# A change to a kernel

A Trainium2 kernel in raw Bass. Each change is traced through the code before it is run; then its result is given, and at the end why.

## The inputs

From the reference program:

~~~python
D_MODEL = 2048
BATCH = 1
SEQ = 256
DEPTH = 1
POOL_WIDTH = D_MODEL // 2
POOL_WINDOWS = (2, 4, 8, 16)
POOL_GROUP = POOL_WIDTH // len(POOL_WINDOWS)
LRU_WIDTH = D_MODEL // 2
LRU_HEADS = 8
LRU_HEAD_DIM = LRU_WIDTH // LRU_HEADS
CONV_WIDTH = 4
LRU_C = 8.0
MIX_WIDTH = POOL_WIDTH + LRU_WIDTH
IN_PROJ_WIDTH = POOL_WIDTH + 2 * LRU_WIDTH
PEER_HEADS = 8
PEER_N_KEYS = 128
PEER_N_EXPERTS = PEER_N_KEYS * PEER_N_KEYS
PEER_D_KEY = 256
PEER_HALF = PEER_D_KEY // 2
PEER_TOPK = 16
PEER_CHUNK = 128
EPS = 1e-6
CHUNK = 64
Q_BLOCK = 128
SB_HEADS = 8
SB_HEAD_DIM = 128
D_SB = SB_HEADS * SB_HEAD_DIM
D_CONV = D_MODEL // 2
CONV_WIDTH_2 = 31
D_FF = 4 * D_MODEL
IN_SPLITS = (D_SB, D_SB, D_SB, D_CONV, D_CONV, D_MODEL, D_MODEL)
D_IN = sum(IN_SPLITS)
_drawn_inputs = setup_inputs
def setup_inputs(seed=0):
    out = dict(first_inputs(seed))
    for name, value in second_inputs(seed + 1).items():
        if name != "x":
            out[name + "_2"] = value
    return out
def setup_inputs(seed=0):
    import zlib
    import numpy as np
    out = dict(_drawn_inputs(seed))
    spreads = {}
    factors = {'pool_b': 3.428,
     'gate_a_b': 22.026,
     'gate_x_b': 21.4,
     'g_pre_mix_2': 3.081,
     'g_conv_ln_2': 46.533,
     'b_conv_ln_2': 44.447,
     'g_post_mix_2': 10.321,
     'g_pre_mlp_2': 32.573,
     'g_post_mlp_2': 62.31,
     'b_in_2': 4.02,
     'b_dw_2': 5.443}
    for name, (base, spread) in spreads.items():
        noise = np.random.default_rng([zlib.crc32(name.encode()), seed]).standard_normal(out[name].shape)
        drawn = base * np.exp(spread * noise) if base else spread * noise
        out[name] = __import__('jax').numpy.asarray(drawn.astype(out[name].dtype))
    for name, factor in factors.items():
        out[name] = (out[name] * factor).astype(out[name].dtype)
    return out
~~~

## The kernel

This version passes the check below. Parts that the changes do not touch are left out, as marked.

~~~python
from contextlib import ExitStack
import concourse.bass as bass
from concourse import mybir
from concourse.alu_op_type import AluOpType as ALU
F32 = mybir.dt.float32
F32R = mybir.dt.float32r
BF16 = mybir.dt.bfloat16
U32 = mybir.dt.uint32
ACT = mybir.ActivationFunctionType
AX = mybir.AxisListType
T = 256
NRAW = 8
NW = 7
# ... lines 14 to 18 left out
COL0 = {}
NCOL = 0
for _n, _c in COLS:
    COL0[_n] = NCOL
    NCOL += _c
CI, CTRI, CONE, CIOTA, CRC, CEND = 0, 128, 256, 384, 512, 576
N = 544
LX, PL, GT, OT, WQ = 0, 8, 16, 24, 40
KEPT = 8
UB = [56 + 16 * c for c in range(KEPT)] + [56 + 32 * c for c in range(KEPT, 8)]
# ... lines 29 to 36 stand in the diff
POOL_G = (3, 2, 1, 0)
def stage_of(u):
# ... lines 39 to 57 left out
    if u < MG:
        return "sg", (u - SG) // 2, (u - SG) % 2
    if u < YO:
# ... lines 61 to 69 stand in the diff
        HALVES += [(_u + _n, _p) for _p in range(2) for _n in range(GROUPS[_u])]
    elif _u not in INSIDE:
        HALVES += [(_u, 0), (_u, 1)]
NH = len(HALVES)
# ... lines 74 to 80 stand in the diff
for _u in range(N):
    _n[_u in SCALE_V] += STAGE[_u][0] in ("lx", "pl", "gt", "wq", "u", "gb", "ga", "qkv", "sg")
    SCALED.append(_n[_u in SCALE_V])
TSQ = []
# ... lines 85 to 92 left out
MIX_POOL = (4, 7)
MIX_DVE = [n for n in range(len(MIX)) if n not in MIX_POOL]
# ... lines 95 to 108 stand in the diff
BETA_AT = {13: (0,), 15: (1,), 17: (2,), 18: (3,)}
SCAN_AT = {16: (0,), 17: (1,), 18: (2, 3), 19: (4, 5), 20: (6, 7)}
GATES_AT = {5: (0, 1), 6: (2,), 7: (3, 4), 8: (5, 6), 9: (7,)}
# ... lines 112 to 117 stand in the diff
        return (0, range(4)) if u == VB[0] - 1 else None
    if u == VB[0]:
# ... lines 120 to 125 stand in the diff
    if _u >= WQ + 6 and _u % 2 == 0:
# ... lines 127 to 143 left out
def build(nc, ins, out):
    ctx = ExitStack()
    with ctx:
        def sb(name, shape, dt=F32):
            return ctx.enter_context(nc.sbuf_tensor(name, shape, dt))
        def ps(name):
            return ctx.enter_context(nc.psum_tensor(name, [128, 512], F32))
        def sem(name):
            return ctx.enter_context(nc.semaphore(name))
        def region(nbytes, name, *layouts):
            out = {}
            for layout in layouts:
                with ExitStack() as c:
                    for n, shape, dt in layout:
                        out[n] = c.enter_context(nc.sbuf_tensor(n, shape, dt))
            sb(name, [128, nbytes // 4])
            return out
# ... lines 161 to 167 stand in the diff
                    [("zb_pad0", [128, 24, T], F32), ("S1", [128, 8, T], F32)],
# ... lines 169 to 199 left out
        col = sb("col", [128, NCOL])
        sp4 = sb("sp4", [128, 3, 8])
        rtok = sp4[:, 0, 0:2]
        gpp, warm = sb("gpp", [128, 16]), sb("warm", [128, 1])
        io16 = sb("io16", [128, 256], BF16)
        R1, R2, R3 = (sb(f"R{i}", [128, T]) for i in range(3))
        acc, tQ = [sb(f"acc{i}", [128, T]) for i in range(2)], [sb(f"tQ{i}", [128, T]) for i in range(2)]
        tcol = sb("tcol", [128, 2])
        tA = [sb(f"tA{i}", [128, T]) for i in range(3)]
        tS = [sb(f"tS{i}", [128, T]) for i in range(4)]
        GB = [ps(f"G{i}") for i in range(4)]
# ... lines 211 to 216 stand in the diff
        XC, rg, ig, sqx, U1, U2 = (rr[n] for n in ("XC", "rg", "ig", "sqx", "U1", "U2"))
        XL, UP, upab = [rr["XL0"], rr["XL1"]], [rr["UP0"], rr["UP1"]], [ry["upa"], ry["upb"]]
        Vk, Ik, If, tpf, sm, mr = rr["Vk"], rr["Ik"], rr["If"], rr["tpf"], rr["sm"], [rr["mr0"], rr["mr1"]]
        eqs, fxs, cd = [rr["eq0"], rr["eq1"]], [rr["fx0"], rr["fx1"]], [rr["cd0"], rr["cd1"]]
# ... lines 221 to 226 stand in the diff
        SGS, SGC = rr["SGS"], rr["SGC"]
        def C(name, i=0):
            return col[:, COL0[name] + i:COL0[name] + i + 1]
        def over(r, n):
            return r[:, :].unsqueeze(1).broadcast_to([128, n, T])
        s_raw = [sem(f"s_raw{i}") for i in range(NRAW)]
# ... lines 233 to 238 left out
        s_hr = [sem("s_hr0"), sem("s_hr1")]
        s_gc, s_out = sem("s_gc"), sem("s_out")
        s_hi, s_lo, s_mm, s_low, s_join, s_scl, s_scv = (
            sem(n) for n in ("s_hi", "s_lo", "s_mm", "s_low", "s_join", "s_scl", "s_scv"))
        s_zxh, s_zx, s_zph, s_zp, s_zgh, s_zg, s_zhh, s_zh, s_zah, s_za = (
            sem(n) for n in ("s_zxh", "s_zx", "s_zph", "s_zp", "s_zgh", "s_zg", "s_zhh", "s_zh", "s_zah", "s_za"))
# ... lines 245 to 252 stand in the diff
        s_xa = sem("s_xa")
        s_key, s_top, s_route, s_cand, s_ctop, s_if, s_dga, s_eq, s_ifx, s_pkd, s_sel = (
            sem(n) for n in ("s_key", "s_top", "s_route", "s_cand", "s_ctop", "s_if", "s_dga", "s_eq", "s_ifx", "s_pkd", "s_sel"))
        s_sfs, s_sfe, s_sfn = sem("s_sfs"), sem("s_sfe"), sem("s_sfn")
        s_ag, s_gta, s_vea, s_ved, s_vtp, s_vad = (
            sem(n) for n in ("s_ag", "s_gta", "s_vea", "s_ved", "s_vtp", "s_vad"))
        s_xg, s_nfp, s_nfd, s_rc, s_xs = (
            sem(n) for n in ("s_xg", "s_nfp", "s_nfd", "s_rc", "s_xs"))
        s_ucp, s_sgl, s_glu, s_dw, s_qkv, s_vtm, s_vt, s_qk, s_zt, s_spx, s_spm1, s_trm, s_tri, s_ex, s_avm, s_av = (
            sem(n) for n in ("s_ucp", "s_sgl", "s_glu", "s_dw", "s_qkv", "s_vtm", "s_vt", "s_qk", "s_zt", "s_spx", "s_spm1", "s_trm", "s_tri", "s_ex", "s_avm", "s_av"))
        s_sig, s_lns, s_lnu, s_lnc, s_lnq, s_lnt, s_lnx, s_sgm, s_sil = (
# ... lines 264 to 271 stand in the diff
            if st == "lx":
                return ins["w_in"][8 + i, p], ZA, ks
            if st == "pl":
                return ins["w_in"][2 * POOL_G[i // 2] + i % 2, p], ZA, ks
# ... lines 276 to 293 left out
            if st == "sg":
                return ins["w_in2"][40 + 16 * c + i, p], ZA, ks
            if st == "mg":
                return ins["w_sc"][i, p], ZB, ks
            if st == "yo":
# ... lines 299 to 305 stand in the diff
            return b + 1 - sum(BANK[w] < b for w in NARROW)
# ... lines 307 to 311 left out
        def done(u, p=1):
            return POS[u][p] + 1
        xcut = (0, 1, 4, 8, 12, 16)
        VM = [(MB[0], MB[1]), (GB[0], GB[1]), (GB[2], GB[3]), (MB[2], MB[3])]
        def by_token(q, h):
# ... lines 317 to 322 stand in the diff
        def sync_program(sp_):
            def piece(i):
                sp_.dma_start(X[:, xcut[i]:xcut[i + 1], :], ins["xT"][:, xcut[i]:xcut[i + 1], :]).then_inc(s_x[i], 16)
            piece(0)
            sp_.dma_start(col[:, 0:16], ins["cols"][:, 0:16]).then_inc(s_g1, 16)
            for h, (u, p) in enumerate(HALVES):
                if h in (1, 3, 4, 6):
                    piece((1, 3, 4, 6).index(h) + 1)
# ... lines 331 to 344 stand in the diff
            def operand_ready(u, k):
                st, i, c = STAGE[u]
                if u == LX:
                    pe.wait_ge(s_zx, k + 1)
                elif u == OT and k < 8:
                    pe.wait_ge(s_zp, OUT_ORDER.index(k) + 1)
# ... lines 351 to 358 left out
                elif u == MG:
                    pe.wait_ge(s_zc, k - 7)
                elif u == YO:
# ... lines 362 to 369 stand in the diff
                if b >= 4:
                    pe.wait_ge(s_join, b - 3)
                if BANK[F0] <= b < BANK[F0] + 4:
                    pe.wait_ge(s_vad, 4 if b % 4 < 2 else 6)
            def high(u, p, k, G, first):
                w = hi[POS[u][p] % NW][:, k % 8, :]
                Z = weights(u, p)[1]
# ... lines 377 to 393 left out
            def half(u, p):
# ... lines 395 to 399 left out
                ks = list(enumerate(weights(u, p)[2]))
# ... lines 401 to 412 left out
            def expert_half(u, p):
# ... lines 414 to 420 left out
                whi = hi[POS[u][p] % NW][:, :, :].rearrange("p (q k) f -> p q k f", k=2)
                wlo = lo[POS[u][p] % NRAW][:, :, :].rearrange("p (q k) f -> p q k f", k=2)
                for x in range(2):
                    for h, G in enumerate(VM[q]):
                        zhi, zlo = (ZB[:, 2 * n + x, at:at + 128] for at in (128 * h, 256 + 128 * h))
                        pe.matmul(G[:, :], zhi, whi[:, :, x, :], start=c == 0 and n == 0 and x == 0, stop=False, skip_group_check=True)
                        pe.matmul(G[:, :], zhi, wlo[:, :, x, :], start=False, stop=False, skip_group_check=True)
# ... lines 428 to 433 stand in the diff
                for i in range(4 * q, 4 * q + 4):
                    for h in range(2):
                        at = 128 * (i % 4)
                        t = pe.transpose(by_feature(i)[:, 128 * h:128 * h + 128], by_token(q, h)[:, at:at + 128], ident)
# ... lines 438 to 484 left out
            def scores(i):
                M, S = MB[(14 + i) % 4], tS[TSQ[WQ + i] % 4]
# ... lines 487 to 497 left out
            def attention(a, step):
                h0 = 2 * a
                if step == 0:
# ... lines 501 to 503 left out
                    for h in (h0, h0 + 1):
                        for b in range(2):
                            at = 256 * (h - h0) + 128 * b
                            t = pe.transpose(MB[0][:, at:at + 128], qkv[:, h % 4, 2, 128 * b:128 * b + 128], ident)
                    t.then_inc(s_vtm, 1)
                    for n in range(2):
                        M, q, k = MB[1 + n], qkv[:, (h0 + n) % 4, 0, :], qkv[:, (h0 + n) % 4, 1, :]
# ... lines 511 to 515 left out
                        pe.matmul(M[:, 256:384], k[:, 128:256], q[:, 128:256], start=True, stop=True,
                                  skip_group_check=True).then_inc(s_qk, 1)
                if step == 1:
                    pe.wait_ge(s_spm1, a + 1)
                    pe.wait_ge(s_vt, a + 1)
                    for n in range(2):
                        M, S = MB[(3, 0)[n]], sp[a % 2]
                        pe.matmul(M[:, 0:256], tri, S[:, n, 0:256], start=True, stop=False, skip_group_check=True)
                        pe.matmul(M[:, 128:256], ones, S[:, n, 256:384], start=False, stop=True, skip_group_check=True)
                        pe.matmul(M[:, 256:384], tri, S[:, n, 256:384], start=True, stop=True,
                                  skip_group_check=True).then_inc(s_trm, 1)
                if step == 2:
                    pe.wait_ge(s_ex, a + 1)
                    pe.wait_ge(s_zt, 2 * a + 1)
                    M, Z = MB[1], zs[a % 2]
                    for n in range(2):
                        v = VT[:, (h0 + n) % 4, :]
                        pe.matmul(M[:, 256 * n:256 * n + 256], v[:, 0:128], Z[:, n, 0:256], start=True, stop=False,
                                  skip_group_check=True)
# ... lines 535 to 564 stand in the diff
            for u in range(N + 1):
                if u == M0:
                    total(0, acc[0], tQ[1], (s_acc, 59), (s_sqr, 64)).then_inc(s_mean, 1)
                    bank_free(BANK[M0])
                    weights_ready(POS[M0][0])
                    for n in range(11):
# ... lines 571 to 583 stand in the diff
                if u in range(V_LAST + 4, F0, 4):
                    expert_turn((u - V_LAST) // 4 - 1)
                if u == 3:
                    pe.wait_ge(s_con, 32)
                    total(0, tQ[0], tQ[1], (s_fs, 3), (s_fs, 6)).then_inc(s_mean, 1)
# ... lines 589 to 604 left out
                if u == SG + 20:
                    total(2, R1, None, (s_lns, 7)).then_inc(s_mean, 1)
                if u == SG + 24:
# ... lines 608 to 613 stand in the diff
                halves = []
# ... lines 615 to 654 left out
        def scalar_program(act):
# ... lines 656 to 667 left out
            def evac(u, part):
# ... lines 669 to 738 left out
                if u == M0 - 1 and part == 1:
                    G = GB[BANK[u] % 4][:, 0:256]
# ... lines 741 to 746 left out
                    for r in (MB[3][:, 0:256], R2[:, :]):
                        act.activation(r, MB[0][:, 0:256], ACT.Sqrt, scale=1.0 / 2048, bias=C("eps")).then_inc(s_root, 1)
                    post_mix()
                if u == M0 - 1 and part == 2:
# ... lines 751 to 779 stand in the diff
                        act.wait_ge(s_pmp, 2 * MIX_POOL.index(n) + 2)
                    else:
                        act.wait_ge(s_pmd, 2 * MIX_DVE.index(n) + 2)
                    act.activation(ZA[:, a:b, 0:256], mixed(n), ACT.Copy).then_inc(s_zrh, 1)
                    if n == 6:
                        prep(2 * M0 + 6)
            def gate_split(c, pairs):
                for n in pairs:
                    if c:
# ... lines 789 to 794 stand in the diff
                act.activation(by_token(q, 0), VM[q][0][:, :], ACT.Copy).then_inc(s_vea, 1)
            def expert_sum(i):
                act.wait_ge(s_vad, i // 2 + 1)
                if i >= 2:
                    act.wait_ge(s_acc, 2 * i + 12)
# ... lines 800 to 806 left out
            def gates(j):
                M = MB[(j + 1) % 4]
# ... lines 809 to 865 left out
            def squares(i):
                act.activation(sqx[:, 4 * i:4 * i + 4, :], X[:, 4 * i:4 * i + 4, :], ACT.Square).then_inc(s_sqx, 1)
            squares(0)
            squares(1)
            for u in range(N + 1):
                if u == F0:
                    expert_out(3)
# ... lines 873 to 883 stand in the diff
                    clear_g(u - WQ - 3)
                if u == 0:
                    squares(2)
                    squares(3)
# ... lines 888 to 975 left out
                if u == M0 + 10:
                    for n in range(4):
                        if n == 3:
                            act.wait_ge(s_rsd, 5)
# ... lines 980 to 985 stand in the diff
                dve.wait_ge(s_hi, h + 1)
                dve.tensor_tensor(lo[r][:, :, :], raw[r][:, :].rearrange("p (k n) -> p k n", k=8),
                                  hi[w][:, :, :].bitcast(F32), ALU.subtract).then_inc(s_lo, 1)
            def join(u, dst, n=0):
                b = BANK[u] + n
                dve.wait_ge(s_low, low_of(b))
                dve.tensor_tensor(dst, GB[b % 4][:, 0:256], tA[b % 3][:, :], ALU.add).then_inc(s_join, 1)
            def scale(u, b, R):
# ... lines 994 to 1019 left out
            def evac(u, part):
# ... lines 1021 to 1079 left out
                if u == M0 - 1 and part == 1:
                    prep(2 * M0 + 5)
                if st == "yo" and i < 15 and part == 1:
                    join(u, Y[:, i, :])
                if u == M0 - 1 and part == 1:
# ... lines 1085 to 1111 stand in the diff
                    dve.wait_ge(s_zrh, n + 1)
                    dve.tensor_tensor(ZA[:, a:b, 256:512], mixed(n), ZA[:, a:b, 0:256].bitcast(F32),
                                      ALU.subtract).then_inc(s_zr, 1)
                dve.wait_ge(s_root, 6)
# ... lines 1116 to 1167 left out
            def top16(srcs, vals, idxs, width, sem_, at, last):
                R = [mr[t][:, 0:width] for t in range(2)]
# ... lines 1170 to 1263 left out
            def softmax(t, step):
# ... lines 1265 to 1268 left out
                else:
                    dve.wait_ge(s_sfe, t + 1)
                    dve.tensor_reduce(sm[:, t, 0:8], g3, AX.X, ALU.add).then_inc(s_sfn, 1)
                    dve.wait_ge(s_sfn, 3 * t + 1)
                    dve.reciprocal(sm[:, t, 0:8], sm[:, t, 0:8]).then_inc(s_sfn, 1)
# ... lines 1274 to 1279 stand in the diff
            def expert_add(n):
                x = X[:, 2 * n:2 * n + 2, :].rearrange("p k t -> p (k t)")
# ... lines 1282 to 1340 left out
            for u in range(N + 1):
# ... lines 1342 to 1344 left out
                    expert_out(3)
# ... lines 1346 to 1351 stand in the diff
                    q = 3 if u == F0 else (u - V_LAST - 5) // 4
# ... lines 1353 to 1482 left out
                if u == M0 + 18:
                    dve.wait_ge(s_mean, 8)
                    dve.tensor_scalar(R3[:, :], MB[2][:, 0:256], 1.0 / 2048, C("eps"), ALU.mult, ALU.add).then_inc(s_rn, 1)
                    dve.tensor_tensor(R2[:, :], R2[:, :], R2[:, :], ALU.mult).then_inc(s_rn, 1)
                    dve.wait_ge(s_rn, 2)
                    dve.tensor_tensor(R3[:, :], R3[:, :], R2[:, :], ALU.mult).then_inc(s_rn, 1)
# ... lines 1489 to 1509 stand in the diff
                pool.tensor_tensor(b, b, R[:, :], ALU.mult).then_inc(s_scl, 1)
            def evac(u, part):
                st, i, c = STAGE[u]
# ... lines 1513 to 1537 left out
                if st == "yo" and part == 1 and 0 < i < 15:
# ... lines 1539 to 1541 left out
                    pool.tensor_tensor(acc[0][:, :], acc[0][:, :], tQ[(i - 1) % 2][:, :], ALU.add).then_inc(s_acc, 1)
                if u == M0 - 1 and part == 1:
                    pool.wait_ge(s_root, 7)
                    for n in MIX_POOL:
                        a, e = MIX[n]
# ... lines 1547 to 1564 stand in the diff
                if c < 2:
# ... lines 1566 to 1591 left out
            for u in range(N + 1):
# ... lines 1593 to 1621 left out
                for c in range(KEPT):
                    first, step = (VB[c - 1] + 4, 2) if c else (VB[0] - 6, 1)
# ... lines 1624 to 1639 left out
                if M0 + 5 <= u < M0 + 8:
                    n = u - M0 - 5
# ... lines 1642 to 1654 stand in the diff
            sync_program(e)
# ... lines 1656 to 1667 left out
def _gemm(w):
    K, N = w.shape
# ... lines 1670 to 1680 left out
    before = (i[:, None] < i[None, :]).astype(f)
# ... lines 1682 to 1729 left out
~~~

## The check

Each version is built for the chip and then run in the instruction-level simulator with its race detector on. The run must end, and the outputs must be finite and agree with the reference within bounds. A version can fail by a data race, a semaphore race, a deadlock, NaN or inf, wrong values, a read of memory that it has not written, or a refusal by the build. The simulator fills memory that was never written with NaN and refuses most reads of bytes that still belong to an earlier tile.

## Change 1, to the kernel above

~~~diff
--- before.py
+++ after.py
@@ -29,8 +29,8 @@
 VB = [56 + 16 * KEPT + 16 * c for c in range(KEPT)] + [b + 16 for b in UB[KEPT:]]
 F0, SG, MG, YO = 312, 352, 384, 400
 M0 = 416
-UPB = [M0 + 32 * c for c in range(4)]
-DNB = [M0 + 16 + 32 * c for c in range(4)]
+UPB = [M0 + 16 * c for c in range(4)]
+DNB = [M0 + 64 + 16 * c for c in range(4)]
 GROUPS = {LX: 3, F0: 2, M0: 3}
 INSIDE = [g + n for g, c in GROUPS.items() for n in range(1, c)]
 OUT_ORDER = (6, 7, 4, 5, 2, 3, 0, 1)
@@ -61,9 +61,10 @@
         return "mg", u - MG, 0
     if u < M0:
         return "yo", u - YO, 0
-    c, j = divmod(u - M0, 32)
-    return ("up", j, c) if j < 16 else ("dn", j - 16, c)
+    c, j = divmod(u - M0, 16)
+    return ("up", j, c) if c < 4 else ("dn", j, c - 4)
 STAGE = [stage_of(u) for u in range(N)]
+BY_TOKEN = [st in ("v", "dn") for st, i, c in STAGE]
 HALVES = []
 for _u in range(N):
     if _u in GROUPS:
@@ -74,7 +75,7 @@
 POS = [[0, 0] for _ in range(N)]
 for _h, (_u, _p) in enumerate(HALVES):
     POS[_u][_p] = _h
-BANK = [u + max(0, min(u, YO) - MG) - max(0, min(u, F0) - VB[0]) for u in range(N + 1)]
+BANK = [u + max(0, min(u, YO) - MG) - sum(BY_TOKEN[:u]) for u in range(N + 1)]
 SCALE_V = list(range(OT)) + list(range(UB[0], VB[0])) + list(range(F0, MG))
 SCALED = []
 _n = [0, 0]
@@ -95,14 +96,11 @@
 MIX_OF = [n for n, (a, b) in enumerate(MIX) for _ in range(a, b)]
 def evacuated_at(u):
     held = {0: 4, 1: 4, 2: 4, 3: 5, WQ: WQ + 2, F0: F0 + 3, F0 + 1: F0 + 3, M0: M0 + 3, M0 + 1: M0 + 3, M0 + 2: M0 + 4}
-    return [w for w in range(max(0, u - 3), min(u, N)) if held.get(w, w + 1) == u and STAGE[w][0] != "v"]
+    return [w for w in range(max(0, u - 3), min(u, N)) if held.get(w, w + 1) == u and not BY_TOKEN[w]]
 def split_ahead(u):
     return [h for h in ((6,) if u == 0 else (2 * u + 5, 2 * u + 6)) if h < NH]
-NARROW = (M0 - 1, N - 1)
-PHASED = [19, OT + 1, MG, YO + 1, M0 + 3, M0 + 5, M0 + 17, M0 + 19] + [
-    u for c in range(1, 4) for u in (UPB[c], DNB[c] + 1)]
-OUT_E, OUT_D, OUT_P = (0, 1, 2), (3, 4, 5), (6, 7)
-OUT_PAIRS = (6, 3, 4, 5, 7)
+NARROW = (M0 - 1,)
+PHASED = [19, OT + 1, MG, YO + 1, M0 + 3, M0 + 5]
 ROUTE_AT = {61: ((0, 0),), 62: ((1, 0), (2, 0), (3, 0)), 63: ((0, 1), (1, 1)), 64: ((2, 1), (3, 1), (0, 2)),
             65: ((1, 2), (2, 2), (3, 2)), 66: ((0, 3),), 67: ((1, 3), (2, 3), (3, 3))}
 INPUT_AT = {9: (0, 1, 2), 11: (3,)}
@@ -112,6 +110,7 @@
 SPLIT_X = {0: (0,), 3: (1, 2), 7: (3,), 11: (4, 5)}
 TAIL_END = [7, 13, 18, 22]
 V_LAST = VB[KEPT - 1]
+D_LAST = DNB[3]
 SUMS_AT = {V_LAST + 4 * q + 5 + n: t for q in range(3) for n, t in enumerate(((4 * q, 4 * q + 1), (4 * q + 2,), (4 * q + 3,)))}
 def gates_split_at(u):
     if u < VB[0]:
@@ -120,6 +119,10 @@
         return 0, range(4, 8)
     c, n = divmod(u - VB[0] + 3, 16)
     return (c, (2 * n, 2 * n + 1)) if n < 4 and 0 < c < KEPT else None
+def up_split_at(u):
+    c, n = divmod(u - DNB[0] + 3, 16)
+    return (c, (2 * n, 2 * n + 1)) if n < 4 and 0 < c < 4 else None
+LAST_ORDER = [(p, h) for h in range(2) for p in range(4)] + [(p, h) for p in range(4, 8) for h in range(2)]
 ROUNDS = [(t, h) for h in range(8) for t in range(2)]
 TOP_AT, CAND_AT = {}, {}
 for _u in range(WQ + 4, WQ + 22):
@@ -161,7 +164,9 @@
         wts = [region(4096, f"wts{i}", [(f"raw{i}", [128, HALF], F32)], [(f"lo{i}", [128, 8, 128], F32R)]) for i in range(NRAW)]
         raw, lo = [wts[i][f"raw{i}"] for i in range(NRAW)], [wts[i][f"lo{i}"] for i in range(NRAW)]
         hi = [sb(f"hi{i}", [128, 8, 128], F32R) for i in range(NW)]
-        ZA = sb("ZA", [128, 16, 512], F32R)
+        za = region(32768, "za_mem", [("ZA", [128, 16, 512], F32R)],
+                    [("grow", [128, 2048], F32), ("sqt", [128, 8], F32), ("base", [128, 2], F32)])
+        ZA, grow, sqt, base = za["ZA"], za["grow"], za["sqt"], za["base"]
         X = sb("X", [128, 16, T])
         zb = region(32768, "zb_mem",
                     [("ZB", [128, 16, 512], F32R)],
@@ -211,6 +216,7 @@
         MB = [ps(f"M{i}") for i in range(4)]
         scr = nc.dram_tensor("g_scratch", [128 * 128 * T, 1], F32, kind="Internal").ap()
         hscr = nc.dram_tensor("h_scratch", [KEPT - 2, 128, 16 * T], F32, kind="Internal").ap()
+        row = nc.dram_tensor("row_scratch", [16, 128], F32, kind="Internal").ap()
         ident, tri, ones, iota = (con[:, c:c + 128] for c in (CI, CTRI, CONE, CIOTA))
         iota16 = con[:, CIOTA:CIOTA + 16]
         ZB, Y, S1, O, CV, A1, Gc = zb["ZB"], ry["Y"], zb["S1"], ry["O"], ry["CV"], rr["A1"], rr["Gc"]
@@ -221,6 +227,7 @@
         TS, TP, selb, sel = zb["TS"], zb["TP"], zb["selb"], zb["sel"]
         zero, IXF, IDX = zb["zero"], zb["IXF"], zb["IDX"]
         HB = [Y, A1]
+        UP_KEPT = [None, U1, U2, Y]
         qkv, VT, neg = zb["qkv"], zb["VT"], zb["neg"]
         zs, sp = [zb["zs0"], zb["zs1"]], [zb["sp0"], zb["sp1"]]
         UC = [rr[f"UC{i}"] for i in range(5)]
@@ -245,8 +252,7 @@
         s_zih, s_zi, s_zoh, s_zo, s_zch, s_zc, s_zmh, s_zm, s_zrh, s_zr, s_zfh, s_zf = (
             sem(n) for n in ("s_zih", "s_zi", "s_zoh", "s_zo", "s_zch", "s_zc", "s_zmh", "s_zm", "s_zrh", "s_zr", "s_zfh", "s_zf"))
         s_mean, s_root, s_rcp, s_sqr, s_acc = (sem(n) for n in ("s_mean", "s_root", "s_rcp", "s_sqr", "s_acc"))
-        s_fo, s_pad, s_gpp, s_sqx, s_fs = (
-            sem(n) for n in ("s_fo", "s_pad", "s_gpp", "s_sqx", "s_fs"))
+        s_pad, s_gpp, s_sqx, s_fs = (sem(n) for n in ("s_pad", "s_gpp", "s_sqx", "s_fs"))
         s_spa, s_spd, s_cv, s_gate, s_sg, s_dec, s_sq, s_b0, s_b1, s_scan, s_gel, s_gm = (
             sem(n) for n in ("s_spa", "s_spd", "s_cv", "s_gate", "s_sg", "s_dec", "s_sq", "s_b0", "s_b1", "s_scan", "s_gel", "s_gm"))
         s_tail, s_pmm, s_pd = sem("s_tail"), sem("s_pmm"), sem("s_pd")
@@ -264,8 +270,8 @@
             sem(n) for n in ("s_sig", "s_lns", "s_lnu", "s_lnc", "s_lnq", "s_lnt", "s_lnx", "s_sgm", "s_sil"))
         s_mg, s_u, s_yg, s_pmd, s_pmp, s_rsd, s_rsp, s_rsq, s_rss, s_rn = (
             sem(n) for n in ("s_mg", "s_u", "s_yg", "s_pmd", "s_pmp", "s_rsd", "s_rsp", "s_rsq", "s_rss", "s_rn"))
-        s_rl, s_dy, s_yd, s_last, s_fm, s_fd, s_fp = (
-            sem(n) for n in ("s_rl", "s_dy", "s_yd", "s_last", "s_fm", "s_fd", "s_fp"))
+        s_rl, s_row, s_yd, s_base, s_yh, s_last, s_fd = (
+            sem(n) for n in ("s_rl", "s_row", "s_yd", "s_base", "s_yh", "s_last", "s_fd"))
         def weights(u, p):
             st, i, c = STAGE[u]
             ks = range(8 * p, 8 * p + 8)
@@ -299,7 +305,9 @@
                 return ins["w_o"][i, p], ZA, ks
             if st == "up":
                 return ins["w_up"][16 * c + i, p], ZA, ks
-            return ins["w_down"][i, 2 * c + p], ZB, ks
+            q, n = i // 4, 2 * (i % 4) + p
+            part = ins["w_down"][4 * q:4 * q + 4, 2 * c + n // 4, :, 256 * (n % 4):256 * (n % 4) + 256]
+            return part.rearrange("q p f -> p q f"), ZB, range(2 * n, 2 * n + 2)
         def scaled(u):
             return (s_scv if u in SCALE_V else s_scl), SCALED[u]
         def low_of(b):
@@ -317,6 +325,10 @@
             return A1[:, 4 * q + 2 * h:4 * q + 2 * h + 2, :].rearrange("p k t -> p (k t)")
         def by_feature(i):
             return VM[i // 4][i % 4 // 2][:, 256 * (i % 2):256 * (i % 2) + 256]
+        DM = [(MB[0], MB[1]), (MB[2], MB[3]), (GB[0], GB[1]), (GB[2], GB[3])]
+        LM = MB + GB
+        def down_by_token(q, h):
+            return U1[:, 4 * q + 2 * h:4 * q + 2 * h + 2, :].rearrange("p k t -> p (k t)")
         def spilled(u):
             n = u - UB[2]
             return s_hs[n % 4], 16 * (n // 4 + 1)
@@ -331,14 +343,11 @@
                 if h >= NRAW:
                     sp_.wait_ge(s_mm, h - NRAW + 1)
                 r = raw[h % NRAW][:, :]
-                if STAGE[u][0] == "v":
+                if BY_TOKEN[u]:
                     r = r.rearrange("p (q f) -> p q f", q=4)
                 sp_.dma_start(r, weights(u, p)[0]).then_inc(s_raw[h % NRAW], 16)
-            for n in OUT_PAIRS:
-                if n in OUT_P:
-                    sp_.wait_ge(s_fp, 2 * OUT_P.index(n) + 2)
-                else:
-                    sp_.wait_ge(s_fd, OUT_D.index(n) + 1)
+            for n in range(8):
+                sp_.wait_ge(s_fd, n + 1)
                 sp_.dma_start(out[:, 2 * n:2 * n + 2, :], X[:, 2 * n:2 * n + 2, :]).then_inc(s_out, 16)
             sp_.wait_ge(s_out, 128)
         def tensor_program(pe):
@@ -362,8 +371,6 @@
                     pe.wait_ge(s_zm, k + 1)
                 elif u == M0:
                     pe.wait_ge(s_zr, MIX_OF[k] + 1)
-                elif u in DNB:
-                    pe.wait_ge(s_zf, 16 * c + k + 1)
             def weights_ready(h):
                 pe.wait_ge(s_lo, h + 1)
             def bank_free(b):
@@ -428,6 +435,45 @@
                         m = pe.matmul(G[:, :], zlo, whi[:, :, x, :], start=False, stop=c == 7 and n == 7 and x == 1,
                                       skip_group_check=True)
                 m.then_inc(s_mm, 1)
+            def down_ready(u, p):
+                i, c = STAGE[u][1:]
+                q, n = i // 4, 2 * (i % 4) + p
+                if c == 0 and n == 0 and q == 1:
+                    pe.wait_ge(s_rn, 5)
+                if c == 0 and n == 0 and q == 2:
+                    pe.wait_ge(s_join, BANK[DNB[0]])
+                if q == 0 and c == 0:
+                    pe.wait_ge(s_zf, 2 * n + 2)
+                elif q == 0:
+                    pe.wait_ge(s_za, 56 + 8 * c + n + 1)
+                weights_ready(POS[u][p])
+            def down_product(u, p, x, h):
+                i, c = STAGE[u][1:]
+                q, n = i // 4, 2 * (i % 4) + p
+                G, first, last = DM[q][h], c == 0 and n == 0 and x == 0, c == 3 and n == 7 and x == 1
+                whi = hi[POS[u][p] % NW][:, :, :].rearrange("p (q k) f -> p q k f", k=2)[:, :, x, :]
+                wlo = lo[POS[u][p] % NRAW][:, :, :].rearrange("p (q k) f -> p q k f", k=2)[:, :, x, :]
+                zhi, zlo = (ZB[:, 2 * n + x, at:at + 128] for at in (128 * h, 256 + 128 * h))
+                pe.matmul(G[:, :], zhi, whi, start=first, stop=False, skip_group_check=True)
+                pe.matmul(G[:, :], zhi, wlo, start=False, stop=False, skip_group_check=True)
+                return pe.matmul(G[:, :], zlo, whi, start=False, stop=last, skip_group_check=True)
+            def down_half(u, p):
+                down_ready(u, p)
+                for x in range(2):
+                    for h in range(2):
+                        m = down_product(u, p, x, h)
+                m.then_inc(s_mm, 1)
+            def last_unit(u):
+                for h in range(2):
+                    for p in range(2):
+                        if h == 0:
+                            down_ready(u, p)
+                        for x in range(2):
+                            m = down_product(u, p, x, h)
+                        if h:
+                            m.then_inc(s_mm, 1)
+                    if h == 0:
+                        m.then_inc(s_yh, 1)
             def expert_turn(q):
                 pe.wait_ge(s_vea, q + 1)
                 pe.wait_ge(s_ved, q + 1)
@@ -535,30 +581,21 @@
                         t = pe.matmul(M[:, 256 * n + 128:256 * n + 256], v[:, 128:256], Z[:, n, 256:384], start=False,
                                       stop=True, skip_group_check=True)
                     t.then_inc(s_avm, 1)
-            def last_norm():
-                pair = [GB[(BANK[N - 1] + n + 1) % 4][:, :] for n in range(len(OUT_E))]
-                def add(n, src, first):
-                    k = slice(2 * OUT_E[n], 2 * OUT_E[n] + 2)
-                    return pe.matmul(pair[n], ident, src[:, k, :].rearrange("p k t -> p (k t)"), start=first, stop=not first,
-                                     skip_group_check=True)
-                pe.wait_ge(s_join, BANK[N - 1])
-                pe.wait_ge(s_rsp, 3)
-                add(0, X, True)
-                pe.wait_ge(s_sqr, 80)
-                pe.wait_ge(s_acc, 75)
-                for h in range(2):
-                    for squares in (acc[0], tQ[1]):
-                        t = pe.matmul(MB[3][:, h:h + 1], squares[:, 128 * h:128 * h + 128], ones[:, 0:1],
-                                      start=squares is acc[0], stop=squares is tQ[1], skip_group_check=True)
-                t.then_inc(s_mean, 1)
-                add(1, X, True)
-                pe.wait_ge(s_rcp, 8)
-                for M in (MB[2], GB[BANK[N - 1] % 4]):
-                    pe.matmul(M[:, 0:256], ones, R2[:, :], start=True, stop=True, skip_group_check=True).then_inc(s_last, 1)
-                add(2, X, True)
-                for n in range(len(OUT_E)):
-                    pe.wait_ge(s_fm, n + 1)
-                    add(n, Y, False).then_inc(s_last, 1)
+            def last_scale():
+                for p, h in LAST_ORDER:
+                    if (p, h) == (0, 0):
+                        pe.wait_ge(s_yd, 7)
+                        pe.wait_ge(s_rcp, 8)
+                    if (p, h) == (0, 1):
+                        pe.wait_ge(s_rcp, 10)
+                    if (p, h) == (6, 0):
+                        pe.wait_ge(s_yd, 8)
+                    for n in range(2):
+                        at = 256 * (p % 2) + 128 * n
+                        t = pe.matmul(LM[p][:, 256 * n + 128 * h:256 * n + 128 * h + 128], down_by_token(p // 2, h)[:, at:at + 128],
+                                      R2[:, 128 * h:128 * h + 128], start=True, stop=True, skip_group_check=True)
+                    if h:
+                        t.then_inc(s_last, 1)
             pe.wait_ge(s_pad, 1)
             for width in (512, 512, 512, 128, 128):
                 pe.matmul(MB[3][:, 0:width], zero[:, 0:128], zero[:, 0:width], start=True, stop=True, skip_group_check=True)
@@ -571,13 +608,18 @@
                         pe.matmul(GB[BANK[M0] % 4][:, :], hi[POS[M0][0] % NW][:, n % 8, :], ZB[:, n % 8, :], start=True, stop=True,
                                   skip_group_check=True)
                 if u == N:
-                    last_norm()
+                    last_scale()
                     break
                 if u in GROUPS:
                     group(u)
                 elif STAGE[u][0] == "v":
                     expert_half(u, 0)
                     expert_half(u, 1)
+                elif u == N - 1:
+                    last_unit(u)
+                elif STAGE[u][0] == "dn":
+                    down_half(u, 0)
+                    down_half(u, 1)
                 elif u not in INSIDE:
                     half(u, 0)
                     half(u, 1)
@@ -608,6 +650,12 @@
                     total(3, acc[0], None, (s_lnt, 3)).then_inc(s_mean, 1)
                 if u == M0 + 14:
                     total(2, acc[0], None, (s_rss, 4)).then_inc(s_mean, 1)
+                if u == M0 + 21:
+                    pe.wait_ge(s_rn, 4)
+                    for h in range(2):
+                        t = pe.matmul(MB[3][:, h:h + 1], R3[:, 128 * h:128 * h + 128], ones[:, 0:1], start=True, stop=True,
+                                      skip_group_check=True)
+                    t.then_inc(s_mean, 1)
         def walk(u, evac, prep):
             units, halves = evacuated_at(u), split_ahead(u)
             if u == M0:
@@ -751,29 +799,9 @@
                     act.wait_ge(s_join, BANK[u] + 1)
                     for k in (14, 15):
                         act.activation(Y[:, k, :], Y[:, k, :], ACT.Copy, scale=C("gpost", k)).then_inc(s_yg, 1)
-                if st == "up" and part == 3:
-                    act.wait_ge(s_rl, 16 * c + i + 1)
-                    if c and i == 0:
-                        act.wait_ge(s_mm, done(DNB[c - 1] + 15))
+                if st == "up" and c == 0 and part == 3:
+                    act.wait_ge(s_rl, i + 1)
                     act.activation(ZB[:, i, 0:256], b[:, :], ACT.Copy).then_inc(s_zfh, 1)
-                if st == "dn" and c == 3 and part == 2:
-                    act.wait_ge(s_join, BANK[u] + 1)
-                    if i >= 2:
-                        act.wait_ge(s_acc, min(i, 15) + 59)
-                    act.activation(tQ[i % 2][:, :], Y[:, i, :], ACT.Square).then_inc(s_sqr, 1)
-                    act.activation(Y[:, i, :], Y[:, i, :], ACT.Copy, scale=C("gpostmlp", i)).then_inc(s_yd, 1)
-                    if i == 15:
-                        act.wait_ge(s_mean, 9)
-                        act.activation(rtok, MB[3][:, 0:2], ACT.Sqrt, scale=1.0 / 2048, bias=C("eps")).then_inc(s_root, 1)
-                        act.wait_ge(s_last, 2)
-                        act.activation(R1[:, :], GB[BANK[u] % 4][:, 0:256], ACT.Copy).then_inc(s_fo, 1)
-                        for n, p in enumerate(OUT_E):
-                            act.wait_ge(s_last, n + 3)
-                            act.activation(X[:, 2 * p:2 * p + 2, :].rearrange("p k t -> p (k t)"),
-                                           GB[(BANK[N - 1] + n + 1) % 4][:, :], ACT.Copy).then_inc(s_fo, 1)
-                        for n, p in enumerate(OUT_E):
-                            act.wait_ge(s_fo, n + 2)
-                            act.dma_start(out[:, 2 * p:2 * p + 2, :], X[:, 2 * p:2 * p + 2, :]).then_inc(s_out, 16)
             def post_mix():
                 for n, (a, b) in enumerate(MIX):
                     if n in MIX_POOL:
@@ -789,6 +817,22 @@
                         act.wait_ge(s_mm, done(VB[c] - 4 + n // 2, n % 2))
                     act.wait_ge(s_gta, 4 * c + n // 2 + 1)
                     act.activation(ZB[:, 2 * n:2 * n + 2, 0:256], HB[c % 2][:, 2 * n:2 * n + 2, :], ACT.Copy).then_inc(s_zah, 1)
+            def up_split(c, pairs):
+                for n in pairs:
+                    act.wait_ge(s_mm, done(DNB[c] - 4 + n // 2, n % 2))
+                    act.wait_ge(s_rl, 16 * c + 2 * n + 2)
+                    act.activation(ZB[:, 2 * n:2 * n + 2, 0:256], UP_KEPT[c][:, 2 * n:2 * n + 2, :], ACT.Copy).then_inc(s_zah, 1)
+            def down_squares(q, h):
+                unused = U2[:, 0:2, :].rearrange("p k t -> p (k t)")
+                if q == 0 and h == 0:
+                    act.wait_ge(s_za, 80)
+                if 2 * q + h:
+                    act.wait_ge(s_sqr, 64 + 2 * q + h)
+                act.activation(unused, DM[q][h][:, :], ACT.Square, accum_out=sqt[:, 2 * q + h:2 * q + h + 1]).then_inc(s_sqr, 1)
+            def last_root(h):
+                act.wait_ge(s_base, 4)
+                act.wait_ge(s_sqr, 71 + h)
+                act.activation(rtok[:, h:h + 1], sqt[:, 6 + h:7 + h], ACT.Sqrt, scale=1.0 / 2048, bias=base[:, h:h + 1]).then_inc(s_root, 1)
             def expert_out(q):
                 act.wait_ge(s_mm, done(V_LAST + 4 * q + 3))
                 act.wait_ge(s_za, 64)
@@ -873,11 +917,23 @@
                 walk(u, evac, prep)
                 if gates_split_at(u):
                     gate_split(*gates_split_at(u))
+                if up_split_at(u):
+                    up_split(*up_split_at(u))
+                if u == DNB[0] + 2:
+                    act.wait_ge(s_mm, done(DNB[0] - 1))
+                    act.wait_ge(s_row, 16)
+                    act.dma_start(grow[:, :], row.rearrange("c p -> (c p)").partition_broadcast(128)).then_inc(s_row, 16)
+                if u in (D_LAST + 4, D_LAST + 8, D_LAST + 12):
+                    act.wait_ge(s_mm, done(u - 1))
+                    down_squares((u - D_LAST) // 4 - 1, 0)
+                    down_squares((u - D_LAST) // 4 - 1, 1)
                 if u in range(V_LAST + 4, F0, 4):
                     expert_out((u - V_LAST) // 4 - 1)
                 for i in SUMS_AT.get(u, range(12, 16) if u == F0 else ()):
                     expert_sum(i)
                 if u == F0:
+                    act.dma_start(row.rearrange("c p -> p c"), col[:, COL0["gpostmlp"]:COL0["gpostmlp"] + 16],
+                                  allow_slow_non_contiguous=True).then_inc(s_row, 16)
                     act.wait_ge(s_mm, done(F0 - 1))
                     act.dma_start(neg[:, :], ins["con"][:, CEND + 384:CEND + 768]).then_inc(s_mn, 16)
                 if WQ + 3 <= u < WQ + 19:
@@ -980,6 +1036,12 @@
                         else:
                             act.wait_ge(s_rsp, n + 1)
                         act.activation(Y[:, 4 * n:4 * n + 4, :], X[:, 4 * n:4 * n + 4, :], ACT.Square).then_inc(s_rsq, 1)
+            act.wait_ge(s_yh, 1)
+            down_squares(3, 0)
+            last_root(0)
+            act.wait_ge(s_mm, done(N - 1))
+            down_squares(3, 1)
+            last_root(1)
         def vector_program(dve):
             def prep(h):
                 r, w = h % NRAW, h % NW
@@ -1085,27 +1147,12 @@
                     post_mix()
                 if st == "up" and part == 2:
                     dve.wait_ge(s_join, BANK[u] + 1)
-                    dve.scalar_tensor_tensor(out=b[:, :], in0=b[:, :], scalar=0.0, in1=b[:, :], op0=ALU.max,
-                                             op1=ALU.mult).then_inc(s_rl, 1)
-                if st == "up" and part == 3:
-                    dve.wait_ge(s_zfh, 16 * c + i + 1)
+                    dve.scalar_tensor_tensor(out=UP_KEPT[c][:, i, :] if c else b[:, :], in0=b[:, :], scalar=0.0, in1=b[:, :],
+                                             op0=ALU.max, op1=ALU.mult).then_inc(s_rl, 1)
+                if st == "up" and c == 0 and part == 3:
+                    dve.wait_ge(s_zfh, i + 1)
                     dve.tensor_tensor(ZB[:, i, 256:512], b[:, :], ZB[:, i, 0:256].bitcast(F32),
                                       ALU.subtract).then_inc(s_zf, 1)
-                if u == N - 1 and part == 1:
-                    dve.wait_ge(s_mm, done(u))
-                    dve.tensor_tensor(Y[:, i, :], GB[BANK[u] % 4][:, 0:256], Y[:, i, :], ALU.add).then_inc(s_join, 1)
-                if st == "dn" and u < N - 1 and part == 1:
-                    if c:
-                        dve.wait_ge(s_dy, 16 * (c - 1) + i + 1)
-                    elif i == 0:
-                        dve.wait_ge(s_rss, 4)
-                    join(u, Y[:, i, :])
-                if u == N - 1 and part == 2:
-                    dve.wait_ge(s_root, 8)
-                    dve.reciprocal(rtok, rtok).then_inc(s_rcp, 1)
-                    dve.wait_ge(s_rcp, 7)
-                    dve.tensor_tensor(R2[:, :].rearrange("p (h t) -> p h t", h=2), ident.unsqueeze(1).broadcast_to([128, 2, 128]),
-                                      rtok.unsqueeze(2).broadcast_to([128, 2, 128]), ALU.mult).then_inc(s_rcp, 1)
             def post_mix():
                 def lows(n):
                     a, b = MIX[n]
@@ -1274,6 +1321,30 @@
                     dve.wait_ge(s_sfn, 3 * t + 2)
                     dve.tensor_tensor(g3, g3, sm[:, t, 0:8].unsqueeze(2).broadcast_to([128, 8, 16]),
                                       ALU.mult).then_inc(s_sfn, 1)
+            def up_split(c, pairs):
+                for n in pairs:
+                    dve.wait_ge(s_zah, 56 + 8 * c + n + 1)
+                    dve.tensor_tensor(ZB[:, 2 * n:2 * n + 2, 256:512], UP_KEPT[c][:, 2 * n:2 * n + 2, :],
+                                      ZB[:, 2 * n:2 * n + 2, 0:256].bitcast(F32), ALU.subtract).then_inc(s_za, 1)
+            def down_out(q, h):
+                if q == 0 and h == 0:
+                    dve.wait_ge(s_row, 32)
+                dve.tensor_tensor(down_by_token(q, h), DM[q][h][:, :], grow[:, 512 * q:512 * q + 512], ALU.mult).then_inc(s_yd, 1)
+            def down_base():
+                for n, (a, b) in enumerate(((sqt[:, 0:2], sqt[:, 2:4]), (base[:, :], sqt[:, 4:6]))):
+                    dve.wait_ge(s_sqr, 68 + 2 * n)
+                    if n:
+                        dve.wait_ge(s_base, n)
+                    dve.tensor_tensor(base[:, :], a, b, ALU.add).then_inc(s_base, 1)
+                dve.wait_ge(s_base, 2)
+                dve.tensor_scalar(base[:, :], base[:, :], 1.0 / 2048, None, ALU.mult).then_inc(s_base, 1)
+                dve.wait_ge(s_base, 3)
+                dve.tensor_tensor(base[:, :], base[:, :], tcol[:, :], ALU.add).then_inc(s_base, 1)
+            def last_turn(h):
+                dve.wait_ge(s_root, 8 + h)
+                dve.reciprocal(rtok[:, h:h + 1], rtok[:, h:h + 1]).then_inc(s_rcp, 1)
+                dve.wait_ge(s_rcp, 7 + 2 * h)
+                dve.tensor_scalar(R2[:, 128 * h:128 * h + 128], ident, rtok[:, h:h + 1], None, ALU.mult).then_inc(s_rcp, 1)
             def expert_out(q):
                 dve.wait_ge(s_mm, done(V_LAST + 4 * q + 3))
                 dve.tensor_copy(by_token(q, 1), VM[q][1][:, :]).then_inc(s_ved, 1)
@@ -1346,6 +1417,14 @@
                 walk(u, evac, prep)
                 if gates_split_at(u):
                     gate_split(*gates_split_at(u))
+                if up_split_at(u):
+                    up_split(*up_split_at(u))
+                if u in (D_LAST + 4, D_LAST + 8, D_LAST + 12):
+                    dve.wait_ge(s_mm, done(u - 1))
+                    down_out((u - D_LAST) // 4 - 1, 0)
+                    down_out((u - D_LAST) // 4 - 1, 1)
+                if u == D_LAST + 13:
+                    down_base()
                 if u in range(V_LAST + 4, F0, 4):
                     expert_out((u - V_LAST) // 4 - 1)
                 if u == F0 or u in range(V_LAST + 5, F0, 4):
@@ -1489,21 +1568,21 @@
                     dve.wait_ge(s_rn, 3)
                     dve.scalar_tensor_tensor(out=R3[:, :], in0=R3[:, :], scalar=C("eps16"), in1=R3[:, :], op0=ALU.mult,
                                              op1=ALU.mult).then_inc(s_rn, 1)
-            dve.wait_ge(s_yd, 16)
-            dve.wait_ge(s_last, 1)
-            root = over(MB[2][:, 0:256], 2)
-            for n in OUT_E:
+                if u == M0 + 23:
+                    dve.wait_ge(s_mean, 9)
+                    dve.tensor_scalar(tcol[:, :], MB[3][:, 0:2], 1.0 / 2048, None, ALU.mult).then_inc(s_rn, 1)
+            dve.wait_ge(s_yh, 1)
+            down_out(3, 0)
+            last_turn(0)
+            dve.wait_ge(s_mm, done(N - 1))
+            down_out(3, 1)
+            last_turn(1)
+            dve.wait_ge(s_rsp, 3)
+            for n in range(8):
                 k = slice(2 * n, 2 * n + 2)
-                dve.tensor_tensor(Y[:, k, :], Y[:, k, :], root, ALU.mult).then_inc(s_fm, 1)
-            for m, n in enumerate(OUT_D):
-                k = slice(2 * n, 2 * n + 2)
-                P = MB[(0, 1, 3)[m]][:, :].rearrange("p (k t) -> p k t", k=2)
-                dve.tensor_tensor(P, Y[:, k, :], root, ALU.mult).then_inc(s_fm, 1)
-            for m, n in enumerate(OUT_D):
-                k = slice(2 * n, 2 * n + 2)
-                P = MB[(0, 1, 3)[m]][:, :].rearrange("p (k t) -> p k t", k=2)
-                dve.wait_ge(s_fm, len(OUT_E) + m + 1)
-                dve.tensor_tensor(X[:, k, :], X[:, k, :], P, ALU.add).then_inc(s_fd, 1)
+                dve.wait_ge(s_last, n + 1)
+                x = X[:, k, :].rearrange("p k t -> p (k t)")
+                dve.tensor_tensor(x, x, LM[n][:, :], ALU.add).then_inc(s_fd, 1)
         def pool_program(pool):
             def scale(u, b, R):
                 pool.wait_ge(s_join, BANK[u] + 1)
@@ -1547,18 +1626,6 @@
                         pool.tensor_tensor(U1[:, a:e, :], U1[:, a:e, :], over(R2, e - a), ALU.mult).then_inc(s_pmp, 1)
                         pool.wait_ge(s_pmp, 2 * MIX_POOL.index(n) + 1)
                         pool.tensor_tensor(U2[:, a:e, :], U2[:, a:e, :], U1[:, a:e, :], ALU.add).then_inc(s_pmp, 1)
-                if st == "dn" and c and u < N - 1 and part == 1:
-                    t = tA[BANK[u] % 3]
-                    pool.wait_ge(s_low, low_of(BANK[u]))
-                    pool.tensor_tensor(t[:, :], t[:, :], Y[:, i, :], ALU.add).then_inc(s_dy, 1)
-                if st == "dn" and c == 3 and part == 2:
-                    if i == 0:
-                        pool.wait_ge(s_rn, 4)
-                        pool.tensor_copy(acc[0][:, :], R3[:, :]).then_inc(s_acc, 1)
-                    if i < 15:
-                        pool.wait_ge(s_sqr, i + 65)
-                        pool.wait_ge(s_acc, i + 60)
-                        pool.tensor_tensor(acc[0][:, :], acc[0][:, :], tQ[i % 2][:, :], ALU.add).then_inc(s_acc, 1)
             def gate_kept(c, n):
                 k = slice(4 * n, 4 * n + 4)
                 B = HB[c % 2]
@@ -1642,13 +1709,6 @@
                     k = slice(4 * n, 4 * n + 4)
                     pool.wait_ge(s_rsd, n + 1)
                     pool.tensor_tensor(X[:, k, :], X[:, k, :], Y[:, k, :], ALU.add).then_inc(s_rsp, 1)
-            pool.wait_ge(s_yd, 16)
-            pool.wait_ge(s_fo, 1)
-            for m, n in enumerate(OUT_P):
-                k = slice(2 * n, 2 * n + 2)
-                pool.tensor_tensor(Y[:, k, :], Y[:, k, :], over(R1, 2), ALU.mult).then_inc(s_fp, 1)
-                pool.wait_ge(s_fp, 2 * m + 1)
-                pool.tensor_tensor(X[:, k, :], X[:, k, :], Y[:, k, :], ALU.add).then_inc(s_fp, 1)
         block = ctx.enter_context(nc.Block())
         @block.sync
         def _(e):
~~~

### Trace

1. The diff, in order.
- UPB, DNB, `stage_of`: four up chunks (M0..M0+63), then four down chunks (M0+64..M0+127). `BY_TOKEN`, `BANK`, `evacuated_at`, `NARROW`, `PHASED` follow; `D_LAST`, `up_split_at`, `LAST_ORDER` are new.
- ZA becomes a region that also holds `grow`, `sqt`, `base`; DRAM `row` and `UP_KEPT` = None, U1, U2, Y are added.
- s_fo, s_dy, s_fm, s_fp go; s_row, s_base, s_yh come.
- `weights` for "dn"; `DM`, `LM`, `down_by_token` over U1.
- sync: token layout for the loads, and eight output stores.
- PE: `down_half`, `last_unit`, `last_scale`, and a total at M0+21.
- ACT: `up_split`, `down_squares`, `last_root`, two DMAs. DVE: `up_split`, `down_out`, `down_base`, `last_turn`, final adds. Pool: the dn work leaves.

2. Weight shape. The old `w_down[i, 2*c+p]` filled a 1024-wide half, eight k-tiles of 128. The new slice takes four i's, block `2*c + n//4`, and 256 columns at `256*(n%4)`, giving [128, 4, 256] after the rearrange and matching raw as `q=4`. For c=0, i=0, p=0, n=0: k-tiles 0 and 1. For i=15, p=1: q=3, n=7, k-tiles 14 and 15 of the chunk, offset 768 of block 2c+1. `range(2n, 2n+2)` and `ZB[:, 2*n+x]` agree. Each product is 512 columns, one bank.

3. Is ZB overwritten while the previous chunk still reads it? For c=1, `up_split_at(DNB[1]-3)` gives pairs (0,1). ACT waits `done(DNB[c] - 4 + n//2, n%2)`, the q=3 half with the same n and so the last reader. The last pair, n=7, waits on unit DNB[1]-1, half 1, at u=DNB[1]. s_za stands at 64 after the experts (`act.wait_ge(s_za, 64)`). PE then wants 56+8+0+1=65 for c=1, n=0, and 88 for c=3, n=7. DVE wants the same s_zah counts. This closes without a cycle, since the split for units DNB[c] and later is issued up to three units ahead.

4. Kept buffers. Y is first overwritten by chunk 3, at M0+48. The removed `dve.wait_ge(s_rss, 4)` guarded it. PE's `total(2, acc[0], None, (s_rss, 4))` at M0+14 leads to s_mean 8, which DVE awaits at M0+18, so the order survives. U1 and U2 come after DVE's s_zrh waits in post_mix. For c=0, b is read by ACT, then by DVE after s_zfh, so the next join into that tile is ordered after ACT's read.

5. PSUM start of down. DM[0] is MB0/MB1; MB0's reads by ACT precede the s_zrh, s_zr chain that PE awaits. DM[1] waits s_rn 5: four at M0+18 and one at M0+23 after MB[3] is read. DM[2] waits `s_join, BANK[DNB[0]]`, meaning every up bank is joined; DM[3] follows on the same queue. s_mean 9 comes from M0+21, matching DVE's wait.

6. `grow` over ZA: ACT waits `done(DNB[0] - 1)`, so the last ZA matmul has finished. row[c, p] = col[p, c], hence the flat index is the feature. s_row goes 16, then 32, each awaited before use. sqt and base lie past grow's 8192 bytes inside a 32768-byte region, and are written by ACT and DVE before they are read.

7. Does dropping `bias=C("eps")` lose epsilon? R3 holds eps16 times the squared scale; 128 equal partition terms over 2048 give one eps16/16. That is already the epsilon of the unnormalised rows, so the removed eps was an extra. It closes as to values, taking eps16 as 16 times eps (its definition is left out).

8. Tail counts. s_sqr starts at 64: q,h = 0,0 gives 65; q=2 ends at 70; (3,0) 71; (3,1) 72. `down_base` waits 68 and 70, and `last_root` 71+h. s_root reaches 8 and 9. s_rcp goes 7, 8, 9, 10, with PE waiting 8 and 10. s_yd 7 and 8 match. LM[p] halves: p=3, h=0 reads U1 of q=1, ready under s_yd 7. s_last counts p=0 to 7 in order; eight stores make s_out 128. tcol on DVE is ordered through PE's s_rn 5 wait and the later s_mm wait.

9. WAR of PE on the down banks at the end: MB0 is rewritten after s_rcp 8, which follows last_root(0), and so all earlier squares. GB[2] and GB[3] are rewritten after s_yd 8 and s_rcp 10. These close. `last_unit` lets readers take GB[2] while PE fills GB[3], a different bank.

10. ACT against DVE on one bank. At u=D_LAST+4 ACT runs `act.wait_ge(s_mm, done(u - 1))`, then `act.activation(unused, DM[q][h][:, :], ACT.Square, ...)` on MB[0], then MB[1]. DVE runs `dve.wait_ge(s_mm, done(u - 1))`, then `dve.tensor_tensor(down_by_token(q, h), DM[q][h][:, :], grow..., ALU.mult)` on MB[0], then MB[1]. Is there an order between them? ACT's other waits are s_za 80 and its own s_sqr; DVE's other wait is s_row 32. All concern older events. DVE waits on no s_sqr before these reads, and ACT waits on no s_yd. So both engines read the same 128 partitions of MB[0], released by the same count.

11. The same pairing recurs at D_LAST+8 (MB2, MB3), at D_LAST+12 (GB0, GB1), and in the tail, where `s_yh` 1 releases both onto GB[2] and `done(N-1)` both onto GB[3]. The Trainium skill's PSUM page says ScalarE and VectorE on one bank and quadrant at once raise a collision, read against read included, and colliding readers mostly get wrong data. The removed `last_norm` made the root product twice, `for M in (MB[2], GB[BANK[N - 1] % 4])`, one bank for each of the two readers; `expert_out` gives ACT bank h=0 and DVE bank h=1. The new code has no such separation.

12. Weighing. Counts, shapes, overlays and PE hazards close. The unordered ACT and DVE reads of one bank stand, first at D_LAST+4 and on four occasions in all. The forecast is a PSUM bank conflict; the remaining doubt is whether the check counts two reads as one.

Verdict before the run: it fails with a data race (chance of passing: 42 in 100).

### Result

The version failed with a data race.

~~~text
PsumBankConflict: PSUM bank conflict (core 0): DVE READ(M0) and the earlier Activation READ(M0) both use PSUM bank 4, partitions 0-31, and nothing orders them: the earlier instruction is Activation instruction #2215 and engine DVE is only synchronized with Activation instructions through #2214.
Prior Instruction I-8189 : ACT Activation wait:S[s_za]>=80 out=[dt.float32@U2_set:[[4096, 128], [1, 512]], dt.float32@sqt_set:[[8, 128], [1, 1]]] in=[dt.float32@M0_set:[[512, 128], [1, 512]], 0, 1, 0] func=ActivationFunctionType.Square  update:S[s_sqr]++1
Current Instruction I-13811 : DVE TensorTensor wait:S[s_row]>=32 out=[dt.float32@U1_set:[[4096, 128], [1, 512]]] in=[dt.float32@M0_set:[[512, 128], [1, 512]], dt.float32@grow_set:[[2048, 128], [1, 512]]] op=AluOpType.mult  update:S[s_yd]++1
~~~

## Trying a fix

Step 10 found this fault: `down_squares(0, 0)` (s_za 80, then s_sqr) and `down_out(0, 0)` (s_row 32) both read M0, unordered. A wait in `down_out` for that square's count, 65 + 2*q + h, orders this pair and, from the same line, those of step 11.

~~~diff
--- before.py
+++ after.py
@@ -1330,4 +1330,5 @@
                 if q == 0 and h == 0:
                     dve.wait_ge(s_row, 32)
+                dve.wait_ge(s_sqr, 65 + 2 * q + h)
                 dve.tensor_tensor(down_by_token(q, h), DM[q][h][:, :], grow[:, 512 * q:512 * q + 512], ALU.mult).then_inc(s_yd, 1)
             def down_base():
~~~

The counts run from 65 for (0, 0) to 72 for (3, 1), so each DVE read follows the ACT read of its bank. No cycle shows: ACT's squares await s_za 80, finished by DVE at D_LAST, and `down_base` already awaits 68 and 70. `last_root(0)` and `last_turn(0)` still precede the second tail pair. The remaining risk is a second fault in the new ZA overlays, the row DMAs or the final PSUM writes, which this stop could have hidden. Chance of passing: 82 in 100.

The patched version passed the check.

The run confirms that the added wait orders the ACT and DVE reads of one bank, and the check finds no second fault behind the first; the patched version was not run on a chip. The reasoning before the run put one count too late: `s_za` 80 is 56 + 8*2 + 8, the last split of chunk 2, which DVE makes at u=DNB[2]; at D_LAST it makes the last of chunk 3, count 88. The wait for 80 closes no cycle either way. The patch cures the fault: all eight DVE reads go through the one line, and each needs its order. It gives up the two engines' overlap on the same bank. ACT may still square bank h=1 while DVE reads bank h=0.

## Why change 1 failed

The deciding rule is in the Trainium skill's PSUM page: ScalarE and VectorE may not use one bank and quadrant at once, reads included. A shared completion count releases both readers but puts neither before the other. Before the change the down results were joined by DVE and squared by ACT from Y, in SBUF, after a wait on `s_join`, so the squares read no down bank, and DVE's `join` itself waited on `s_low` before it read one.

A chip would likely be harmed: the page reports `PSUM_COLLISION` and mostly wrong data for ScalarE and VectorE reads that overlap, and one count releases both here. Not run on a chip.

The trace in hindsight. The trace's forecast was right. Step 10 decided it, and step 11 named the three further places; the message reports only the first, and the patched version orders all four.

Recounted, these hold: `s_za` 65 and 88, `s_sqr` 65, 70, 71 and 72, `s_rn` 5, and 128/2048 = 1/16.

Step 12's doubt is settled: the check does count read against read. Step 7 rested on the left-out definition of `eps16`; the patched version keeps that arithmetic and passes. Step 5's release of the first banks rested partly on left-out lines.

To carry over. When a change lets ScalarE and VectorE both read a matmul result from one PSUM bank after the same completion count, look for a wait between the two reads, or for separate banks or quadrants, since read against read also collides.
